# A change to a kernel

A Trainium2 kernel in Tile. Each change is traced through the code before it is run; then its result is given, and at the end why.

## The inputs

From the reference program:

~~~python
D_MODEL = 1024
BATCH = 1
SEQ = 512
DEPTH = 1
N_HEADS = 8
HEAD_DIM = 64
D_ATT = N_HEADS * HEAD_DIM
IDX_HEADS = 8
IDX_DIM = 32
TOPK_MAX = 256
Q_BLOCK = 128
D_RNN = 1024
RNN_BLOCKS = 16
RNN_BW = D_RNN // RNN_BLOCKS
CONV_W = 4
LRU_C = 8.0
D_FF = 2816
EPS = 1e-6
SPLITS = (D_ATT, HEAD_DIM, HEAD_DIM, IDX_HEADS * IDX_DIM, IDX_DIM, IDX_HEADS,
          D_RNN, D_RNN, D_MODEL, D_MODEL)
N_IN = sum(SPLITS)
kernel_name = "hybrid_dsa_rglru_macaron"
_drawn_inputs = setup_inputs
def setup_inputs(seed: int = 0) -> dict:
    key = jax.random.key(seed)
    ks = jax.random.split(key, 24)
    f32 = jnp.float32
    def w(k, shape, fan_in):
        return jax.random.normal(k, shape, f32) * (fan_in ** -0.5)
    def gain(k, shape):
        return 1.0 + 0.01 * jax.random.normal(k, shape, f32)
    u = jax.random.uniform(ks[13], (DEPTH, D_RNN), f32, minval=0.9, maxval=0.999)
    a0 = u ** (1.0 / LRU_C)
    lam = jnp.log(a0) - jnp.log1p(-a0)
    return {
        "x": jax.random.normal(ks[0], (BATCH, SEQ, D_MODEL), f32),
        "ffn1_norm": gain(ks[1], (DEPTH, D_MODEL)),
        "ffn1_wg": w(ks[2], (DEPTH, D_MODEL, D_FF), D_MODEL),
        "ffn1_wu": w(ks[3], (DEPTH, D_MODEL, D_FF), D_MODEL),
        "ffn1_wd": w(ks[4], (DEPTH, D_FF, D_MODEL), D_FF),
        "mix_norm": gain(ks[5], (DEPTH, D_MODEL)),
        "w_in": w(ks[6], (DEPTH, D_MODEL, N_IN), D_MODEL),
        "conv_w": w(ks[7], (DEPTH, CONV_W, D_RNN), CONV_W),
        "conv_b": 0.01 * jax.random.normal(ks[8], (DEPTH, D_RNN), f32),
        "rg_wa": w(ks[9], (DEPTH, RNN_BLOCKS, RNN_BW, RNN_BW), RNN_BW),
        "rg_ba": 0.01 * jax.random.normal(ks[10], (DEPTH, D_RNN), f32),
        "rg_wx": w(ks[11], (DEPTH, RNN_BLOCKS, RNN_BW, RNN_BW), RNN_BW),
        "rg_bx": 0.01 * jax.random.normal(ks[12], (DEPTH, D_RNN), f32),
        "rg_lam": lam,
        "w_att_proj": w(ks[14], (DEPTH, D_ATT, D_MODEL), D_ATT),
        "w_rnn_proj": w(ks[15], (DEPTH, D_RNN, D_MODEL), D_RNN),
        "w_out": w(ks[16], (DEPTH, D_MODEL, D_MODEL), D_MODEL),
        "ffn2_norm": gain(ks[17], (DEPTH, D_MODEL)),
        "ffn2_wg": w(ks[18], (DEPTH, D_MODEL, D_FF), D_MODEL),
        "ffn2_wu": w(ks[19], (DEPTH, D_MODEL, D_FF), D_MODEL),
        "ffn2_wd": w(ks[20], (DEPTH, D_FF, D_MODEL), D_FF),
        "final_norm": gain(ks[21], (D_MODEL,)),
    }
def setup_inputs(seed=0):
    import zlib
    import numpy as np
    out = dict(_drawn_inputs(seed))
    spreads = {}
    factors = {'ffn1_norm': 8.0,
     'mix_norm': 7.183,
     'conv_b': 12.101,
     'rg_ba': 64.0,
     'rg_bx': 64.0,
     'ffn2_norm': 55.463,
     'final_norm': 30.109}
    for name, (base, spread) in spreads.items():
        noise = np.random.default_rng([zlib.crc32(name.encode()), seed]).standard_normal(out[name].shape)
        drawn = base * np.exp(spread * noise) if base else spread * noise
        out[name] = __import__('jax').numpy.asarray(drawn.astype(out[name].dtype))
    for name, factor in factors.items():
        out[name] = (out[name] * factor).astype(out[name].dtype)
    return out
~~~

## The kernel

This version passes the check below. Parts that the changes do not touch are left out, as marked.

~~~python
from contextlib import ExitStack
import numpy as np
import concourse.bass as bass
import concourse.tile as tile
from concourse import mybir
from concourse._compat import with_exitstack
from concourse.masks import make_identity
F32 = mybir.dt.float32
F32R = mybir.dt.float32r
AF = mybir.ActivationFunctionType
ALU = mybir.AluOpType
P = 128
S = 512
D = 1024
KD = D // P
DFF = 2816
KF = DFF // P
NH = 8
HD = 64
TOPK = 128
QB = 128
NQ = S // QB
EPS = 1e-6
NEG = -3.0e38
TAKEN = -3.4e38
SPLIT = -3.2e38
ENGINES = {mybir.EngineType.PE, mybir.EngineType.DVE, mybir.EngineType.Activation, mybir.EngineType.Pool, mybir.EngineType.SP}
CHUNKS = ((0, 7), (7, 14), (14, 22))
EARLY, LATE, SLACK, HEADS = 0.3, 1.0, 1.5, 4
AHEAD = 3
SLACKI = 2.5
GROUP = 2
AS = 3
SLOTS = 60
RAWS = 3
QLAG = 10.0
WARM = 8
HS = S // 2
LEAD = 4
DIRECT = 4
ORDER = """
i0 i1 k0 v0 e0 q0 x0 x1 q1 x2 r1 x3 g0 q2 x4 g1 g2 q3 x5 g3 r2 x6
g4 r3 g5 x7 a0 r4 g6 a1 r5 g7 r6 a2 a3 a4 a5 r7 a6 a7 R0 R1 R2 R3
R4 R5 R6 A0 A1 A2 A3 A4 A5 A6 R7 A7 O0 O1 O2 O3 O4 O5 O6 O7
"""
V_G1, V_GM, V_G2, V_GF = 0, 8, 16, 24
V_CW, V_CB, V_BA, V_BX, V_LAM = 32, 64, 72, 80, 88
NV = 96
class Plan:
    HOP = {"PE": 0.2, "DVE": 0.12, "ACT": 0.12, "POOL": 0.15, "SP": 0.0, "DMA": 0.0}
    SAME = 0.08
    def __init__(self):
        self.clear()
    def clear(self):
        self.time = dict.fromkeys(("PE", "DVE", "ACT", "POOL", "SP", "DMA"), 0.0)
        self.ready, self.read, self.writer, self.table = {}, {}, {}, None
        self.live = {}
    def rewind(self):
        self.time = dict.fromkeys(self.time, 0.0)
        self.ready, self.read, self.writer = {}, {}, {}
    def seen(self, name, by):
        writer = self.writer.get(name)
        if writer is None:
            return -1.0
        return self.ready[name] + ((0.0 if by == "PE" else self.SAME) if writer == by else self.HOP[writer])
    def engine(self, which, engine):
        return Planned(self, which, engine)
    def add(self, which, cost, outs, ins):
        start = self.time[which]
        for i in ins:
            start = max(start, self.seen(i.name, which))
        for o in outs:
            start = max(start, self.ready.get(o.name, -1.0), self.read.get(o.name, -1.0))
        end = self.time[which] = start + cost
        for i in ins:
            self.read[i.name] = max(end, self.read.get(i.name, 0.0))
        for o in outs:
            self.ready[o.name], self.writer[o.name] = end, which
    def copy(self, out, src):
        size = int(np.prod(out.shape)) * 4
        self.add("SP", 0.65, (), (src,))
        if out.shape[0] == P:
            for n in (self.ready, self.read):
                self.time["SP"] = max(self.time["SP"], n.get(out.name, 0.0))
        self.time["DMA"] = max(self.time["DMA"], self.time["SP"]) + size / 3.4e5
        self.writer[out.name] = "DMA"
        self.ready[out.name] = self.read[src.name] = self.time["DMA"] + (3.0 if out.shape[0] == P else QLAG)
    def take(self, tag, tile):
        self.live.setdefault(tag, {})[tile.name] = False
        return tile
    def drop(self, *tiles):
        for held in self.live.values():
            for t in tiles:
                if t.name in held:
                    held[t.name] = True
    def free(self, tag, bufs):
        held, now = self.live.setdefault(tag, {}), self.time["PE"]
        for n in [n for n, dropped in held.items() if dropped and self.read.get(n, 0.0) + 0.2 < now]:
            del held[n]
        return bufs - len(held)
class Planned:
    TABLES = {"Exp": "exp", "Tanh": "exp", "Silu": "silu", "Sqrt": "sqrt", "Sigmoid": "sigmoid"}
    def __init__(self, plan, which, engine):
        self.plan, self.which, self.engine = plan, which, engine
    def cost(self, name, aps, args, summed):
        n = int(np.prod(aps[0].shape[1:]))
        if self.which == "PE":
            if name == "transpose":
                return 0.111
            n = int(np.prod(aps[2].shape[1:]))
            slow = 4 if aps[1].dtype == F32 or n < 256 else 1
            return max(n, 256 if slow == 1 else 128) * slow / 2400 + 0.0133
        if self.which == "ACT":
            table = self.TABLES.get(next((a.name for a in args if isinstance(a, AF)), None))
            held = self.plan.table
            same = not table or table == held or (table == "exp" and "Tanh" in str(args) and held in ("sigmoid", "silu"))
            self.plan.table = held if same else table
            load = 0.0 if same else 1.3
            half = 0.08 * (aps[0].shape[0] < P)
            columns = sum(a.shape[-1] == 1 for a in aps)
            return load + 0.1 + n / 1200 + half + 0.09 * (columns > 0) + 0.06 * (columns > 1) + 0.1 * summed
        if self.which == "DVE":
            fast = name in ("tensor_scalar", "tensor_copy") and all(bass.MemoryType.PSUM not in str(a.space) for a in aps)
            more = 0.06 * any(a.shape[-1] == 1 for a in aps[1:]) + 0.09 * (aps[0].shape[0] < P)
            if name == "max":
                return 0.115 + int(np.prod(aps[1].shape[1:])) / 960
            more += {"match_replace": 0.1, "tensor_tensor_reduce": 0.03, "tensor_tensor_scan": n / 960}.get(name, 0.0)
            return 0.07 + more + n / (1920 if fast else 960)
        return n * {"tensor_scalar": 1.05, "scalar_tensor_tensor": 1.6, "memset": 1.0}.get(name, 2.25) / 1e3
    def dma_start(self, out, src, **kw):
        self.plan.copy(out, src)
        return self.engine.dma_start(out, src, **kw)
    def __getattr__(self, name):
        call = getattr(self.engine, name)
        def emit(*args, **kw):
            given = list(args) + list(kw.values())
            aps = [a for a in given if hasattr(a, "space")]
            outs = aps[:1] + ([kw["accum_out"]] if "accum_out" in kw else [])
            if name == "tensor_tensor_reduce":
                outs.append(args[-1])
            self.plan.add(self.which, self.cost(name, aps, given, "accum_out" in kw), outs, aps[1:])
            return call(*args, **kw)
        return emit
@with_exitstack
def hybrid_kernel(ctx, tc, xt, vec, w1u, w1d, wm, wki, wrg, watt, wrnn, wout, w2u, w2d, out):
    nc = tc.nc
    plan = Plan()
    V, A = plan.engine("DVE", nc.vector), plan.engine("ACT", nc.scalar)
    G, T = plan.engine("POOL", nc.gpsimd), plan.engine("PE", nc.tensor)
    Q = plan.engine("SP", nc.sync)
    const = ctx.enter_context(tc.tile_pool(name="const", bufs=1))
    resid = ctx.enter_context(tc.tile_pool(name="resid", bufs=1))
    big = ctx.enter_context(tc.tile_pool(name="big", bufs=SLOTS))
    ptp = ctx.enter_context(tc.tile_pool(name="ptp", bufs=1))
    raw = ctx.enter_context(tc.tile_pool(name="raw", bufs=RAWS))
    wsp = ctx.enter_context(tc.tile_pool(name="wsp", bufs=3))
    tmp = ctx.enter_context(tc.tile_pool(name="tmp", bufs=4))
    patt = ctx.enter_context(tc.tile_pool(name="patt", bufs=3))
    small = ctx.enter_context(tc.tile_pool(name="small", bufs=4))
    psp = ctx.enter_context(tc.tile_pool(name="psp", bufs=4, space=bass.MemoryType.PSUM))
    f = lambda ap: ap.bitcast(F32)
    cnt = [0]
    moving = {}
    def nm(s):
        cnt[0] += 1
        return f"{s}_{cnt[0]}"
    def slot(dt=F32, name="s"):
        return plan.take("slot", big.tile([P, S], dt, tag="slot", name=nm(name)))
    def work(name="t", cols=S):
        return plan.take("tmp", tmp.tile([P, cols], F32, tag="tmp", name=nm(name)))
    def awork(name="a"):
        return patt.tile([P, S], F32, tag="att", name=nm(name))
    def psum(tag="mm"):
        return psp.tile([P, S], F32, tag=tag, name=nm(tag))
    def psaux():
        return psum("aux")
    vt = const.tile([P, NV], F32, name="vt")
    x = [resid.tile([P, S], F32, name=f"x{k}") for k in range(KD)]
    ident = const.tile([P, P], F32, name="ident")
    mean = const.tile([P, P], F32, name="mean")
    epst = const.tile([P, 1], F32, name="epst")
    acc = resid.tile([P, S], F32, name="acc")
    rstd = resid.tile([P, S], F32, name="rstd")
    def col(base, k):
        return vt[:, base + k:base + k + 1]
    WMAX = KD * P
    def wtiles(cols):
        r = raw.tile([P, WMAX], F32, tag="raw", name=nm("wr"))[:, :cols]
        h = wsp.tile([P, WMAX], F32R, tag="wh", name=nm("wh"))[:, :cols]
        l = wsp.tile([P, WMAX], F32R, tag="wl", name=nm("wl"))[:, :cols]
        return r, h, l
    def wsplit(r, h, l):
        A.activation(h, r, AF.Copy)
        V.tensor_sub(l, r, f(h))
    def wload(src, cols):
        r, h, l = wtiles(cols)
        Q.dma_start(r, src)
        wsplit(r, h, l)
        return h, l
    def mm3(ps, w, c, y, start, stop):
        h, l = w
        yh, yl = y
        T.matmul(ps, h[:, c], yh, start=start, stop=False)
        T.matmul(ps, h[:, c], yl, start=False, stop=False)
        T.matmul(ps, l[:, c], yh, start=False, stop=stop)
    def gemm(ps, w, ys, ks, first=True, last=True, m=P, since=0, upto=None):
        n = len(ks)
        for i, k in list(enumerate(ks))[since:upto]:
            mm3(ps, w, slice(i * m, (i + 1) * m), ys[k], first and i == 0, last and i == n - 1)
    def split(src, h, l):
        A.activation(h, src, AF.Copy)
        V.tensor_sub(l, src, f(h))
    def square(k, sq, E):
        if E is A:
            A.activation(sq, x[k], AF.Square)
        else:
            E.tensor_mul(sq, x[k], x[k])
    def norm_sum(k):
        if k == 0:
            square(k, acc, A)
        else:
            sq = work("sq")
            square(k, sq, A)
            V.tensor_add(acc, acc, sq)
            plan.drop(sq)
    def norm_tile(k, g, sums=True):
        if sums:
            norm_sum(k)
        yh, yl = slot(F32R, "yh"), slot(F32R, "yl")
        A.activation(yh, x[k], AF.Copy, scale=col(g, k))
        V.scalar_tensor_tensor(yl, x[k], col(g, k), f(yh), op0=ALU.mult, op1=ALU.subtract)
        return yh, yl
    def waits(which, *tiles, aux=0, att=0, slots=0, key=None, mm=0, tmps=0):
        return which, tiles, aux, att, slots, key, mm, tmps
    def norm_steps(*sums, blocks=range(NQ)):
        pc, n = psaux(), len(blocks)
        for i, a in enumerate(sums):
            if i:
                yield waits("PE", a)
            for j, b in enumerate(blocks):
                T.matmul(pc[:, j * QB:(j + 1) * QB], a[:, b * QB:(b + 1) * QB], mean, start=i + j == 0,
                         stop=i == len(sums) - 1 and j == n - 1)
        yield waits("ACT", pc)
        sd = small.tile([P, NQ], F32, tag="st", name=nm("sd"))[:, :n]
        A.activation(sd, pc.rearrange("p (b c) -> p b c", c=QB)[:, :n, 0], AF.Sqrt, bias=epst)
        yield waits("DVE", sd)
        rs = small.tile([P, NQ], F32, tag="m8", name=nm("rs"))[:, :n]
        V.reciprocal(rs, sd)
        yield waits("PE", rs)
        pb = psaux()[:, :n * QB]
        for j in range(n):
            T.transpose(pb[:, j * QB:(j + 1) * QB], rs[:, j:j + 1].to_broadcast([P, P]), ident)
        yield waits("ACT", pb)
        A.activation(rstd[:, blocks[0] * QB:(blocks[-1] + 1) * QB], pb, AF.Copy)
    def norm_rest(steps):
        for _ in steps:
            pass
    lo, hi = slice(0, HS), slice(HS, S)
    def moving_operands(g):
        moving.update((n, []) for n in ("n11", "b21", "t2", "t1", "r", "q", "n22"))
        held = []
        for k in ("pth", "ptl"):
            t = ptp.tile([P, NQ * S], F32R, tag=k, name=nm("cm"))
            held.extend(t[:, i * S:(i + 1) * S] for i in range(NQ))
        def rounded(name, src, sign=1.0):
            o = held.pop(0) if len(held) else slot(F32R, "cm")
            moving[name].append(o)
            A.activation(o[:, lo], src, AF.Copy, scale=sign)
            return o, src
        def moved(name, src, soon=False):
            o, _ = rounded(name, src)
            if soon:
                V.tensor_sub(o[:, hi], src, f(o[:, lo]))
                return
            A.activation(o[:, hi], src, AF.Copy, scale=-1.0)
            G.dma_start(o[:, hi], src, accum_op=ALU.add)
        def negated(o, src):
            V.scalar_tensor_tensor(o[:, hi], src, -1.0, f(o[:, lo]), op0=ALU.mult, op1=ALU.subtract)
        for j in range(KD // 2):
            a, b = slot(F32, "ca"), slot(F32, "cb")
            if j % 2 == 0:
                rs, qs = awork("cr"), slot(F32, "cq")
            r, q = (t[:, (lo, hi)[j % 2]] for t in (rs, qs))
            for o, k in ((a, j), (b, j + KD // 2)):
                V.scalar_tensor_tensor(o, x[k], col(g, k), rstd, op0=ALU.mult, op1=ALU.mult)
            n11 = rounded("n11", a[:, lo], -1.0)
            n22 = rounded("n22", b[:, hi], -1.0)
            V.tensor_sub(r, a[:, hi], b[:, hi])
            V.tensor_sub(a[:, hi], a[:, hi], a[:, lo])
            moved("b21", b[:, lo])
            yield
            negated(*n11)
            V.tensor_sub(a[:, lo], b[:, hi], a[:, hi])
            V.tensor_sub(q, b[:, lo], a[:, lo])
            moved("t1", a[:, hi], j == KD // 2 - 1)
            moved("t2", a[:, lo], j == KD // 2 - 1)
            yield
            negated(*n22)
# ... lines 299 to 301 left out
    def ffn_act(pg, pu):
        tg, tu = work("tg"), slot(F32, "h")
        V.tensor_mul(tg, pg, rstd)
        A.activation(tg, tg, AF.Silu)
        V.tensor_mul(tu, pu, rstd)
        V.tensor_mul(tu, tu, tg)
        return tu
    def ffn_up(y, wu, n0, hs, g, waiting=(), given=()):
        H = KD // 2 * P
        f0 = n0 + DIRECT
        count = KF - f0
        ws = []
        direct = [(n, j) for n in range(n0, f0) for j in range(2)]
        raws, split_, sums, gates = list(given), [], [], []
        def fetch():
            if len(raws) < len(direct):
                r = raw.tile([P, WMAX], F32, tag="raw", name=nm("wr"))
                Q.dma_start(r, wu[direct[len(raws)]])
                raws.append(r)
        def prepare_direct():
            r = raws[len(split_)]
            h, l = (wsp.tile([P, WMAX], F32R, tag=t, name=nm(t)) for t in ("wh", "wl"))
            split_.append((h, l))
            A.activation(h, r, AF.Copy)
            yield
            V.tensor_sub(l, r, f(h))
        def results_direct(d):
            n, j = direct[d]
            if j == 0:
                gates.append(work("tg"))
                V.tensor_mul(gates[-1], sums[d], rstd)
                A.activation(gates[-1], gates[-1], AF.Silu)
                yield
            else:
                h = slot(F32, "h")
                V.tensor_mul(h, sums[d], rstd)
                yield
                V.tensor_mul(h, h, gates.pop())
                hs.append(h)
        def together(*steps):
            steps = list(steps)
            while steps:
                for i in list(steps):
                    try:
                        next(i)
                    except StopIteration:
                        steps.remove(i)
        class W:
            pass
        def load(w):
# ... lines 352 to 354 left out
            o.x = raw.tile([P, WMAX], F32, tag="raw", name=nm("wr"))
# ... lines 356 to 372 left out
        def prepare(i):
            p, w = stream[i]
            o = ws[w]
            if i % 2 == 0:
                units.append([wsp.tile([P, WMAX], F32R, tag=t, name=nm(t)) for t in ("wh", "wl")])
# ... lines 378 to 384 left out
            wsplit({1: lambda: o.x[:, :H], 2: lambda: o.x[:, H:], 6: lambda: o.s2, 5: lambda: o.s1, 7: lambda: o.s3,
                    4: lambda: o.a22, 3: lambda: o.s4}[p](), h, l)
        def products(i):
            p, w = stream[i]
            o = ws[w]
            if p == 1:
                o.beta = psum("mm")
            elif p == 2:
                o.p2 = psum("aux")
            elif p == 5:
                o.gamma = psum("aux")
            acc_ = {2: lambda: o.p2, 5: lambda: o.gamma, 3: lambda: o.gamma}.get(p, lambda: o.beta)()[:, lo]
            h, l = (t[:, i % 2 * H:(i % 2 + 1) * H] for t in units[i // 2])
            starts, opens = p in (1, 2, 5), dict(skip_group_check=p not in (1, 2, 5))
            for j in range(KD // 2):
                c = slice(j * P, (j + 1) * P)
                m = moving[{1: "n11", 2: "b21", 6: "t2", 5: "t1", 7: "r", 4: "q", 3: "n22"}[p]][j]
                T.matmul(acc_, h[:, c], m[:, lo], start=starts and j == 0, stop=False, **opens)
                T.matmul(acc_, h[:, c], m[:, hi], start=False, stop=False, **opens)
                T.matmul(acc_, l[:, c], m[:, lo], start=False, stop=j == KD // 2 - 1, **opens)
        def results(i):
            p, w = stream[i]
            o = ws[w]
# ... lines 408 to 435 left out
        with tc.manual_schedule(engines=ENGINES):
# ... lines 437 to 440 left out
            for d, (n, j) in enumerate(direct):
                sums.append(psum(("aux", "mm")[n % 2]))
                if d == 1:
                    norm_rest(norm)
                    hs.extend(ffn_act(*p) for p in waiting)
                gemm(sums[d], split_[d], y, range(KD), last=False, upto=KD // 2)
                steps = [results_direct(d - 1)] if d else []
# ... lines 448 to 483 left out
            results(len(stream) - 1)
    def halve(hs, n):
        if type(hs[n]) is not tuple:
            hh, hl = slot(F32R, "hh"), slot(F32R, "hl")
            split(hs[n], hh, hl)
            hs[n] = hh, hl
    def ffn_down(hs, wd, done, tiles=KD):
        for n in range(tiles):
            po = psum(("mm", "aux")[n % 2])
            if n == 0:
                ws = [wload(wd[n, :, a * P:b * P], (b - a) * P) for a, b in CHUNKS[:2]]
                for k in range(CHUNKS[0][1]):
                    halve(hs, k)
                for i, (a, b) in enumerate(CHUNKS):
                    gemm(po, ws[i], hs, range(a, b), first=a == 0, last=b == KF)
                    if i == 0:
                        a, b = CHUNKS[2]
                        for k in range(CHUNKS[1][0], CHUNKS[1][1]):
                            halve(hs, k)
                        ws.append(wload(wd[n, :, a * P:b * P], (b - a) * P))
                        for k in range(a, b):
                            halve(hs, k)
            else:
                for a, b in CHUNKS:
                    w = wload(wd[n, :, a * P:b * P], (b - a) * P)
                    gemm(po, w, hs, range(a, b), first=a == 0, last=b == KF)
            V.scalar_tensor_tensor(x[n], po, 0.5, x[n], op0=ALU.mult, op1=ALU.add)
            done(n)
# ... lines 512 to 515 left out
    for _ in range(WARM):
        T.matmul(idle_ps[:, :P], mean, mean, start=True, stop=True)
    WS = [wtiles(KD * P) for _ in range(3)]
    WP = [psum() for _ in range(3)]
# ... lines 520 to 522 left out
    warm = small.tile([P, 1], F32, tag="st", name="warm")
    A.activation(warm, epst, AF.Silu)
    CH = 2
# ... lines 526 to 532 left out
    AH = [ptp.tile([P, NQ * S], F32, tag=k, name=nm("ahead")) for k in ("pth", "ptl")]
    AH = [t[:, i * WMAX:(i + 1) * WMAX] for t in AH for i in range(2)]
    for r, src in zip(AH, (w1u[1, 1], w1u[2, 0], w1u[2, 1], w1u[3, 0])):
        Q.dma_start(r, src)
    def given(r):
        h, l = (wsp.tile([P, WMAX], F32R, tag=t, name=nm(t)) for t in ("wh", "wl"))
        wsplit(r, h, l)
        return h, l
# ... lines 541 to 553 left out
    hs = []
# ... lines 555 to 557 left out
    cc = const.tile([P, 8], F32, name="cc")
    lam = vt[:, V_LAM:V_LAM + 8]
    A.activation(z, lam, AF.Abs)
    A.activation(e, z, AF.Exp, scale=-1.0)
    V.tensor_scalar(z, e, 2.0, None, op0=ALU.add)
# ... lines 563 to 571 left out
    V.scalar_tensor_tensor(cc, cc, 2.0, z, op0=ALU.mult, op1=ALU.add)
    V.tensor_scalar(cc, cc, -8.0, None, op0=ALU.mult)
    hb = vt[:, V_BX:V_BX + 8]
    V.tensor_scalar(hb, hb, 0.5, None, op0=ALU.mult)
# ... lines 576 to 578 left out
    def gate_weights(t):
        yield waits("PE", slots=2)
        r, w = slot(F32, "gr")[:, :2 * P], slot(F32R, "gw")
        h, l = w[:, :2 * P], w[:, 2 * P:]
        Q.dma_start(r, wrg[t])
        yield waits("ACT", r)
        A.activation(h, r, AF.Copy)
        yield waits("DVE", h)
        V.tensor_sub(l, r, f(h))
        plan.drop(r)
        rgw[t] = h, l
# ... lines 590 to 593 left out
    AM, ready = {}, set()
    def aux():
        return plan.take("aux", psaux())
    def main():
        return plan.take("mm", psum())
    def att(name):
        return plan.take("att", awork(name))
    def due(item, slack=None):
        if item[0] is None:
            return True
        which, tiles, na, nt, ns, key, nm, nw = item[0]
# ... lines 605 to 616 left out
    def advance(items, item):
        try:
            item[0] = next(item[1])
            return True
        except StopIteration:
            items.remove(item)
            return False
    found = []
    def masks():
        first = slot(F32, "am")
        G.memset(first[:, :QB], 0.0)
        G.affine_select(out=first[:, :QB], in_=first[:, :QB], pattern=[[-1, QB]], base=0,
                        channel_multiplier=1, compare_op=ALU.is_ge, fill=-NEG)
        yield waits("PE", KI, key="KI")
        steps = [(qb, h) for qb in range(1, NQ) for h in range(8)]
        ams, pls, rls = {}, {}, {}
        for n in range(len(steps) + 4):
# ... lines 634 to 662 left out
            if n < len(steps):
                qb, h = steps[n]
                nk = (qb + 1) * QB
                yield waits("PE", QI[h], aux=1, key=h + 1)
                pl = pls[qb, h] = aux()
                T.matmul(pl[:, :nk], QI[h][:, qb * QB:(qb + 1) * QB], KI[:, :nk], start=True, stop=True)
# ... lines 669 to 671 left out
    def top_keys():
        for _ in range(1, NQ):
# ... lines 674 to 678 left out
            for r in range(TOPK // 8):
                m8 = small.tile([P, 8], F32, tag="m8", name=nm("m8"))
# ... lines 681 to 686 left out
    def head(qb, half, j, out, before):
# ... lines 688 to 692 left out
        KH, KL = KV
        vvv = VV[0].rearrange("p (b c) -> p b c", c=P)
        yield waits("PE", QS[h], KL, aux=1)
        sc = aux()
        T.matmul(sc[:, :nw], QS[h][:, qs], KH[:, :nw], start=True, stop=False)
# ... lines 698 to 700 left out
        st = small.tile([P, 4], F32, tag="st", name=nm("st"))
# ... lines 702 to 713 left out
        V.reciprocal(st[:, 2:3], st[:, 1:2])
        yield waits("ACT", st)
        A.activation(pm[:, :nk], pm[:, :nk], AF.Copy, scale=st[:, 2:3])
        yield waits("PE", pm, aux=1)
        pt = aux()
        for b in range(qb + 1):
# ... lines 720 to 722 left out
        if not out:
            out["n"] = 0
            for k in ("pth", "ptl"):
                out[k] = ptp.tile([P, NQ * S], F32R, tag=k, name=nm(k)).rearrange("p (b c) -> p b c", c=S)
# ... lines 727 to 734 left out
        if out["n"] < 4:
            return
        yield waits("PE", ptl, aux=1)
        po = aux()
        for b in range(qb + 1):
            T.matmul(po, vvv[:, b, :], pth[:, b, :], start=b == 0, stop=False)
            T.matmul(po, vvv[:, b, :], ptl[:, b, :], start=False, stop=b == qb)
        if qb == NQ - 1 and half:
            plan.drop(VV[0])
        yield waits("ACT", po, att=1)
        ready.add((qb, half))
        lo = att("lo")
        A.activation(lo[0:64, :], po[64:128, :], AF.Copy)
        yield waits("DVE", lo)
        v4 = lambda ap: ap[0:64, :].rearrange("p (r s c) -> p r s c", r=2, s=2)
        for r in range(2):
# ... lines 751 to 772 left out
    def idle():
        plan.time["PE"] += 3 * S / 2.4e3
        idles.append(1)
        assert len(idles) < 500, [(i[0], i[1]) for i in follow + active]
        tick()
    idles = []
    jobs, lasts = [], {}
    def dense(src, n, ys, then, m=P):
        jobs.append((src, n, ys, then, m))
    def run_jobs():
        raws, ws, begun = [], [], []
        def fetch():
            if len(raws) < len(jobs):
                src, n, _, _, m = jobs[len(raws)][:5]
                t = wtiles(KD * P)
                Q.dma_start(t[0][:, :n * m], src)
                raws.append(t)
        def begin():
            if len(begun) < len(jobs):
                n, m = jobs[len(begun)][1], jobs[len(begun)][4]
                r, h, l = raws[len(begun)]
                if m == P:
                    A.activation(h[:, :n * P], r[:, :n * P], AF.Copy)
                else:
                    v = lambda t, w: t[:, :n * w].rearrange("p (k c) -> p k c", c=w)
                    rv, hv = v(r, m), v(h, P)
                    A.activation(hv[:, :, 0:m], rv, AF.Copy)
                    A.activation(hv[:, :, m:64], rv[:, :, 0:64 - m], AF.Copy)
                begun.append((r, h, l))
        def prepare():
            if len(ws) < len(begun):
                n, m = jobs[len(ws)][1], jobs[len(ws)][4]
                r, h, l = begun[len(ws)]
                if m == P:
                    V.tensor_sub(l[:, :n * P], r[:, :n * P], f(h[:, :n * P]))
                else:
                    v = lambda t, w: t[:, :n * w].rearrange("p (k c) -> p k c", c=w)
                    rv, hv = v(r, m), v(h, P)
                    V.tensor_sub(hv[:, :, 64:64 + m], rv, f(hv[:, :, 0:m]))
                ws.append((h, l))
# ... lines 813 to 847 left out
    wi = const.tile([P, NQ * 8], F32, name="wi")
    KI = slot(F32R, "KI")
    QI = []
    for k in ("pth", "ptl"):
        q = ptp.tile([P, NQ * S], F32R, tag=k, name=nm("QI"))
        QI.extend(q[:, j * S:(j + 1) * S] for j in range(4))
    KV, VV, QS = [], [], []
    gates, ATT, rnn, hrec, RN, SGR, SGA, M, MS, y2 = [], [], [], [], [], [], [], [], [], []
    YN = []
    def index_key(ps):
        yield waits("DVE", rstd, key="norm", tmps=2)
        kw, kl = work("kw"), work("kl")
        V.tensor_mul(kl[:40, :], ps[64:104, :], rstd[64:104, :])
        V.tensor_mul(kw[:40, :], ps[:40, :], rstd[:40, :])
        V.tensor_add(kw[:40, :], kw[:40, :], kl[:40, :])
        plan.drop(ps, kl)
        yield waits("PE", kw, aux=1)
        pw = aux()
        for b in range(NQ):
# ... lines 867 to 875 left out
    def index_query(t):
        def then(ps):
            yield waits("DVE", rstd, key="norm", tmps=1)
            qf = work("qf")
            V.tensor_mul(qf, ps, rstd)
# ... lines 881 to 896 left out
    def normalize():
        yield waits("PE", acc)
        yield from norm_steps(acc)
        ready.add("norm")
        for k in range(KD):
            yield waits("DVE", rstd, tmps=1)
            t = work("yf")
            V.scalar_tensor_tensor(t, x[k], col(V_GM, k), rstd, op0=ALU.mult, op1=ALU.mult)
# ... lines 905 to 911 left out
    def key_value(ps):
        yield waits("DVE", ps, rstd, key="norm", tmps=1)
        kv = work("kv")
        V.tensor_mul(kv, ps, rstd)
        plan.drop(ps)
        yield waits("PE", kv, aux=1, slots=3)
        KH, KL = slot(F32R, "KH"), slot(F32R, "KL")
        KV.extend((KH, KL))
# ... lines 920 to 953 left out
    def recurrent(t):
        def then(ps):
            yield waits("ACT", ps, slots=1)
            xc = slot(F32, "xc")
            A.activation(xc, ps, AF.Identity, scale=col(V_CW + 24, t), bias=col(V_CB, t))
            yield waits("DVE", xc)
            for j in range(3):
                V.scalar_tensor_tensor(xc[:, 3 - j:], ps[:, :S - 3 + j], col(V_CW + 8 * j, t), xc[:, 3 - j:],
                                       op0=ALU.mult, op1=ALU.add)
            plan.drop(ps)
            yield waits("ACT", xc, slots=2)
            xh, xl = slot(F32R, "xh"), slot(F32R, "xl")
            A.activation(xh, xc, AF.Copy)
            yield waits("DVE", xh)
            V.tensor_sub(xl, xc, f(xh))
            while t not in rgw:
                yield waits("SP")
            yield waits("PE", xl, rgw[t][1], mm=2)
            w, pgs = rgw.pop(t), []
            for b in range(2):
                pgs.append(main())
                mm3(pgs[b], w, slice(b * P, (b + 1) * P), (xh, xl), True, True)
            plan.drop(w[0], xh, xl)
            yield waits("ACT", *pgs, slots=2)
            r, i = slot(F32, "r"), slot(F32, "i")
            A.activation(i, pgs[1], AF.Tanh, scale=0.5, bias=hb[:, t:t + 1])
            fn = AF.Identity if t % GROUP < GROUP - 1 else AF.Sigmoid
            A.activation(r, pgs[0], fn, bias=col(V_BA, t))
            plan.drop(*pgs)
            yield waits("DVE", i)
            V.scalar_tensor_tensor(i, i, 1.0, xc, op0=ALU.add, op1=ALU.mult)
            plan.drop(xc)
            gates.append((t, r, i))
# ... lines 987 to 993 left out
            for t_, r, _ in group:
                yield waits("ACT", r, slots=1, tmps=1)
                c = cc[:, t_:t_ + 1]
                th = slot(F32, "th")
                A.activation(th, r, AF.Tanh, scale=c)
                A.activation(r, r, AF.Exp, scale=c)
                a2 = work("a2")
                A.activation(a2, r, AF.Square)
                yield waits("DVE", a2)
                V.scalar_tensor_tensor(th, a2, 1.0, th, op0=ALU.add, op1=ALU.mult)
                plan.drop(a2)
                ths.append(th)
            yield waits("ACT", th)
            for th in ths:
                A.activation(th, th, AF.Sqrt, scale=-1.0)
            for th, (_, r, i) in zip(ths, group):
                yield waits("DVE", i, th)
                V.scalar_tensor_tensor(i, i, 0.5, th, op0=ALU.mult, op1=ALU.mult)
                V.tensor_tensor_scan(th, r, i, 0.0, ALU.mult, ALU.add)
                plan.drop(r, i)
                hrec.append(th)
        return then
    GK, GC = (2 / np.pi) ** 0.5, 0.044715
    def gelu_gate(t):
        def then(ps):
            yield waits("ACT", ps, slots=1, tmps=1)
            ge, gu = slot(F32, "ge"), work("gu")
            A.activation(gu, ps, AF.Square)
            A.activation(ge, ps, AF.Copy)
            plan.drop(ps)
            yield waits("DVE", ge)
            V.scalar_tensor_tensor(gu, gu, 1 / GC, ge, op0=ALU.add, op1=ALU.mult)
            yield waits("ACT", gu)
            A.activation(gu, gu, AF.Tanh, scale=GK * GC)
            yield waits("DVE", gu)
            V.scalar_tensor_tensor(ge, gu, 1.0, ge, op0=ALU.add, op1=ALU.mult)
            plan.drop(gu)
            while len(hrec) <= t:
                yield waits("SP")
            yield waits("DVE", hrec[t])
            V.scalar_tensor_tensor(ge, ge, 0.5, hrec[t], op0=ALU.mult, op1=ALU.mult)
            plan.drop(hrec[t])
            rnn.append(ge)
            if t < KD - 1:
                return
            for ge in rnn:
                yield waits("ACT", ge, slots=2)
                rh, rl = slot(F32R, "rh"), slot(F32R, "rl")
                A.activation(rh, ge, AF.Copy)
                yield waits("DVE", rh)
                V.tensor_sub(rl, ge, f(rh))
                plan.drop(ge)
                RN.append((rh, rl))
        return then
    def merge_gate(SG, early=False):
        def then(ps):
            yield waits("DVE" if early else "ACT", ps, slots=1, **({"key": "norm"} if early else {}))
            sg = slot(F32, "sg")
            SG.append(sg)
            if early:
                V.tensor_mul(sg, ps, rstd)
                yield waits("ACT", sg)
                A.activation(sg, sg, AF.Tanh, scale=0.5)
            else:
                A.activation(sg, ps, AF.Tanh, scale=0.5)
            plan.drop(ps)
        return then
    def merge_rnn(ps):
        m = SGR.pop(0)
        yield waits("DVE", m)
        V.scalar_tensor_tensor(m, m, 1.0, ps, op0=ALU.add, op1=ALU.mult)
        plan.drop(ps)
        M.append(m)
        if len(M) == KD:
            for r in RN:
                plan.drop(*r)
    def merge_att(ps):
        sg = SGA.pop(0)
        yield waits("DVE", sg)
        V.scalar_tensor_tensor(sg, sg, 1.0, ps, op0=ALU.add, op1=ALU.mult)
        plan.drop(ps)
        m = M.pop(0)
# ... lines 1076 to 1078 left out
        mh, ml = slot(F32R, "mh"), slot(F32R, "ml")
        A.activation(mh, sg, AF.Copy)
        yield waits("DVE", mh)
        V.tensor_sub(ml, sg, f(mh))
        plan.drop(sg)
        MS.append((mh, ml))
    def output(t):
        def then(ps):
            V.scalar_tensor_tensor(x[t], ps, 0.5, x[t], op0=ALU.mult, op1=ALU.add)
            plan.drop(ps)
            yield waits("ACT", x[t], slots=2, tmps=1)
            y2.append(norm_tile(t, V_G2))
        return then
    class Late:
        def __init__(self, got):
            self.got = got
        def __getitem__(self, k):
            while len(self.got()) <= k:
                idle()
            return self.got()[k]
    AT = []
    def split_attention():
        while active or todo:
            yield waits("SP")
        for at in ATT:
            yield waits("ACT", at, slots=2)
            h, l = slot(F32R, "ath"), slot(F32R, "atl")
            A.activation(h, at, AF.Copy)
            yield waits("DVE", h)
            V.tensor_sub(l, at, f(h))
            plan.drop(at)
            AT.append((h, l))
    yn = Late(lambda: YN)
    kinds = {
        "i": lambda t: (wm[5 + t], KD, y, index_query(t)),
        "k": lambda t: (wki, KD, y, index_key, 40),
        "v": lambda t: (wm[4], KD, y, key_value),
        "e": lambda t: (wm[31 + t], KD, y, merge_gate(SGR, True)),
        "q": lambda t: (wm[t], KD, yn, query(t)),
        "x": lambda t: (wm[7 + t], KD, yn, recurrent(t)),
        "g": lambda t: (wm[15 + t], KD, yn, gelu_gate(t)),
        "r": lambda t: (wm[31 + t], KD, yn, merge_gate(SGR)),
        "a": lambda t: (wm[23 + t], KD, yn, merge_gate(SGA)),
        "R": lambda t: (wrnn[t], KD, Late(lambda: RN), merge_rnn),
        "A": lambda t: (watt[t], 4, Late(lambda: AT), merge_att),
        "O": lambda t: (wout[t], KD, Late(lambda: MS), output(t)),
    }
    order = ORDER.split()
    for job in order:
        dense(*kinds[job[0]](int(job[1:])))
    order = dict((job, n) for n, job in enumerate(order))
    jobs[0] += (normalize,)
    jobs[order["R1"]] += (split_attention,)
    for t in range(KD):
        jobs[max(0, order[f"x{t}"] - AHEAD)] += (lambda t=t: gate_weights(t),)
    lasts[max(n for job, n in order.items() if job[0] in "ikve")] = y
    lasts[max(n for job, n in order.items() if job[0] in "qxgra")] = YN
    with tc.manual_schedule(engines=ENGINES):
        run_jobs()
    hs = []
    ffn_up(y2, w2u, 0, hs, V_G2)
    def done(n):
        sq = acc if n == 0 else work("sq")
        square(n, sq, A)
        if n:
            V.tensor_add(acc, acc, sq)
        if n % 3 == 2:
            G.tensor_scalar(x[n], x[n], col(V_GF, n), 0.0, op0=ALU.mult, op1=ALU.add)
    ffn_down(hs, w2d, done, KD - 1)
    n, e = KD - 1, x[KD - 1]
    po = psum()
    for a, b in CHUNKS[:-1]:
        w = wload(w2d[n, :, a * P:b * P], (b - a) * P)
        gemm(po, w, hs, range(a, b), first=a == 0, last=b == CHUNKS[-1][0])
    V.scalar_tensor_tensor(e, po, 0.5, e, op0=ALU.mult, op1=ALU.add)
    a, b = CHUNKS[-1]
    w = wload(w2d[n, :, a * P:b * P], (b - a) * P)
    last = work("last")
    halves = [slice(h * S // 2, (h + 1) * S // 2) for h in range(2)]
    steps = []
    for h in range(2):
        steps.append(norm_steps(acc, last, blocks=(2 * h, 2 * h + 1)))
        next(steps[h])
    pos = [psum()[:, :S // 2] for _ in halves]
    def products(h, i, j):
        for k in range(a + i, min(a + j, b)):
            mm3(pos[h], w, slice((k - a) * P, (k - a + 1) * P), [t[:, halves[h]] for t in hs[k]], k == a, k == b - 1)
    def squares(h):
        c = halves[h]
        V.scalar_tensor_tensor(e[:, c], pos[h], 0.5, e[:, c], op0=ALU.mult, op1=ALU.add)
        V.tensor_mul(last[:, c], e[:, c], e[:, c])
    def finish(h, k):
        c = halves[h]
        if k % 2 or k == 0:
            o[h] = slot(F32, "o")
        oc = o[h].rearrange("p (k c) -> p k c", k=2)
        dst = oc[:, 1 - k % 2, :]
        if k % 3 == 2:
            G.tensor_mul(dst, x[k][:, c], rstd[:, c])
        else:
            V.scalar_tensor_tensor(dst, x[k][:, c], col(V_GF, k), rstd[:, c], op0=ALU.mult, op1=ALU.mult)
        if k in (0, KD - 1):
            Q.dma_start(out[k][:, c], dst)
        elif k % 2 == 0:
            Q.dma_start(out[k - 1:k + 1, :, c].rearrange("k p c -> p k c"), oc)
    o = {}
    with tc.manual_schedule(engines=ENGINES):
        products(0, 0, b)
        squares(0)
        products(1, 0, 3)
        next(steps[0])
        next(steps[0])
        next(steps[0])
        products(1, 3, 5)
        next(steps[0])
        norm_rest(steps[0])
        products(1, 5, b)
        finish(0, 0)
        squares(1)
        for k in range(1, 5):
            finish(0, k)
        next(steps[1])
        next(steps[1])
        next(steps[1])
        norm_rest(steps[1])
        for k in range(5, KD):
            finish(0, k)
        for k in range(KD):
            finish(1, k)
def _tiles(w, kt, m=P):
    k, n = w.shape
    return w.reshape(kt, P, n // m, m).transpose(2, 1, 0, 3).reshape(n // m, P, kt * m)
def _cols(v):
    return v.reshape(-1, KD, P).transpose(2, 0, 1).reshape(P, -1)
def _layout(i):
    up = lambda g, u: np.stack([_tiles(g[0], KD), _tiles(u[0], KD)], axis=1)
    down = lambda d: _tiles(d[0], KF)
    w = i["w_in"][0]
    rg = np.zeros((KD, 2, 64, 2, 2, 64), np.float32)
    for n, g in enumerate(("rg_wa", "rg_wx")):
        for b in range(2):
            rg[:, b, :, n, b] = i[g][0].reshape(KD, 2, 64, 64)[:, b]
    rg = rg.reshape(KD, P, 2 * P)
    vec = np.concatenate(
        [_cols(i[n]) for n in ("ffn1_norm", "mix_norm", "ffn2_norm", "final_norm")]
        + [_cols(i["conv_w"][0]), _cols(i["conv_b"][0]), _cols(i["rg_ba"][0]), _cols(i["rg_bx"][0]), _cols(i["rg_lam"][0])], axis=1)
    return {
        "xt": i["x"][0].T.reshape(KD, P, S),
        "vec": vec,
        "w1u": up(i["ffn1_wg"], i["ffn1_wu"]),
        "w1d": down(i["ffn1_wd"]),
        "wm": _tiles(np.concatenate([w[:, :896], w[:, 936:]], axis=1), KD),
        "wki": _tiles(w[:, 896:936], KD, 40)[0],
        "wrg": rg,
        "watt": _tiles(i["w_att_proj"][0], 4),
        "wrnn": _tiles(i["w_rnn_proj"][0], KD),
        "wout": _tiles(i["w_out"][0], KD),
        "w2u": up(i["ffn2_wg"], i["ffn2_wu"]),
        "w2d": down(i["ffn2_wd"]),
    }
def kernel(**inputs):
    import concourse.bacc as bacc
    from concourse.bass_utils import run_bass_kernel_spmd as run
    arrays = {k: np.ascontiguousarray(v) for k, v in _layout({k: np.asarray(v) for k, v in inputs.items()}).items()}
    nc = bacc.Bacc("TRN2", target_bir_lowering=False, num_devices=1)
    args = [nc.dram_tensor(k, v.shape, mybir.dt.from_np(v.dtype), kind="ExternalInput").ap() for k, v in arrays.items()]
    args.append(nc.dram_tensor("out", (KD, P, S), F32, kind="ExternalOutput").ap())
    with tile.TileContext(nc) as tc:
        hybrid_kernel(tc, *args)
    r = run(nc, [arrays], core_ids=[0])
    return np.ascontiguousarray(r.results[0]["out"].reshape(D, S).T)[None]
~~~

## The check

Each version is built for the chip and then run in the instruction-level simulator with its race detector on. The run must end, and the outputs must be finite and agree with the reference within bounds. A version can fail by a data race, a semaphore race, a deadlock, NaN or inf, wrong values, a read of memory that it has not written, or a refusal by the build. The simulator fills memory that was never written with NaN and refuses most reads of bytes that still belong to an earlier tile. Tile gives a tile its slot at its first write; tiles of one tag take their slots in the order in which the code first writes them, while other ready work may be reordered; a deadlock over slots is found when the kernel is built.

## Change 1, to the kernel above

~~~diff
--- before.py
+++ after.py
@@ -37,6 +37,7 @@
 WARM = 8
 HS = S // 2
 LEAD = 4
+APART = 10
 DIRECT = 4
 ORDER = """
 i0 i1 k0 v0 e0 q0 x0 x1 q1 x2 r1 x3 g0 q2 x4 g1 g2 q3 x5 g3 r2 x6
@@ -142,8 +143,10 @@
             return call(*args, **kw)
         return emit
 @with_exitstack
-def hybrid_kernel(ctx, tc, xt, vec, w1u, w1d, wm, wki, wrg, watt, wrnn, wout, w2u, w2d, out):
+def hybrid_kernel(ctx, tc, xt, vec, w1u, w1d, wm, wki, wrg, watt, wrnn, wout, w2u, w2d, both):
     nc = tc.nc
+    out = both[0].rearrange("(k p c) -> k p c", k=KD, p=P)
+    turned_out = both[1].rearrange("(j p c) -> j p c", j=2, p=P)
     plan = Plan()
     V, A = plan.engine("DVE", nc.vector), plan.engine("ACT", nc.scalar)
     G, T = plan.engine("POOL", nc.gpsimd), plan.engine("PE", nc.tensor)
@@ -1142,69 +1145,80 @@
         square(n, sq, A)
         if n:
             V.tensor_add(acc, acc, sq)
-        if n % 3 == 2:
-            G.tensor_scalar(x[n], x[n], col(V_GF, n), 0.0, op0=ALU.mult, op1=ALU.add)
+        A.activation(x[n], x[n], AF.Copy, scale=col(V_GF, n))
     ffn_down(hs, w2d, done, KD - 1)
     n, e = KD - 1, x[KD - 1]
-    po = psum()
-    for a, b in CHUNKS[:-1]:
-        w = wload(w2d[n, :, a * P:b * P], (b - a) * P)
-        gemm(po, w, hs, range(a, b), first=a == 0, last=b == CHUNKS[-1][0])
+    po, ws = psum(), []
+    for a, b in CHUNKS:
+        ws += [(wload(w2d[n, :, a * P:b * P], (b - a) * P), i) for i in range(b - a)]
+    for k in range(APART):
+        w, i = ws[k]
+        mm3(po, w, slice(i * P, (i + 1) * P), hs[k], k == 0, k == APART - 1)
     V.scalar_tensor_tensor(e, po, 0.5, e, op0=ALU.mult, op1=ALU.add)
-    a, b = CHUNKS[-1]
-    w = wload(w2d[n, :, a * P:b * P], (b - a) * P)
-    last = work("last")
-    halves = [slice(h * S // 2, (h + 1) * S // 2) for h in range(2)]
-    steps = []
-    for h in range(2):
-        steps.append(norm_steps(acc, last, blocks=(2 * h, 2 * h + 1)))
-        next(steps[h])
-    pos = [psum()[:, :S // 2] for _ in halves]
-    def products(h, i, j):
-        for k in range(a + i, min(a + j, b)):
-            mm3(pos[h], w, slice((k - a) * P, (k - a + 1) * P), [t[:, halves[h]] for t in hs[k]], k == a, k == b - 1)
-    def squares(h):
-        c = halves[h]
-        V.scalar_tensor_tensor(e[:, c], pos[h], 0.5, e[:, c], op0=ALU.mult, op1=ALU.add)
+    last, scaled = work("last"), work("eg")
+    steps = norm_steps(acc, last, blocks=(0, 1))
+    next(steps)
+    pc = psaux()
+    for j in range(2):
+        T.matmul(pc[:, j * QB:(j + 1) * QB], acc[:, (2 + j) * QB:(3 + j) * QB], mean, start=j == 0, stop=False)
+    pos = [psum()[:, :HS] for _ in range(2)]
+    def products(h, a, b):
+        for k in range(a, b):
+            w, i = ws[k]
+            mm3(pos[h], w, slice(i * P, (i + 1) * P), [t[:, (lo, hi)[h]] for t in hs[k]], k == APART, k == KF - 1)
+    def squares(c, ps):
+        V.scalar_tensor_tensor(e[:, c], ps, 0.5, e[:, c], op0=ALU.mult, op1=ALU.add)
         V.tensor_mul(last[:, c], e[:, c], e[:, c])
-    def finish(h, k):
-        c = halves[h]
+    def finish(k):
         if k % 2 or k == 0:
-            o[h] = slot(F32, "o")
-        oc = o[h].rearrange("p (k c) -> p k c", k=2)
+            o.append(slot(F32, "o"))
+        oc = o[-1].rearrange("p (k c) -> p k c", k=2)
         dst = oc[:, 1 - k % 2, :]
-        if k % 3 == 2:
-            G.tensor_mul(dst, x[k][:, c], rstd[:, c])
+        if k < KD - 1:
+            V.tensor_mul(dst, x[k][:, lo], rstd[:, lo])
         else:
-            V.scalar_tensor_tensor(dst, x[k][:, c], col(V_GF, k), rstd[:, c], op0=ALU.mult, op1=ALU.mult)
+            V.scalar_tensor_tensor(dst, x[k][:, lo], col(V_GF, k), rstd[:, lo], op0=ALU.mult, op1=ALU.mult)
         if k in (0, KD - 1):
-            Q.dma_start(out[k][:, c], dst)
+            Q.dma_start(out[k], dst)
         elif k % 2 == 0:
-            Q.dma_start(out[k - 1:k + 1, :, c].rearrange("k p c -> p k c"), oc)
-    o = {}
+            Q.dma_start(out[k - 1:k + 1].rearrange("k p c -> p k c"), oc)
+    turned = {}
+    def turn(k, j, src):
+        if k % 4 == 0:
+            turned[j, k // 4] = psum(("mm", "aux")[j == 1 and k == 4])
+        T.transpose(turned[j, k // 4][:, k % 4 * QB:(k % 4 + 1) * QB], src[:, (2 + j) * QB:(3 + j) * QB], ident)
+    o = []
     with tc.manual_schedule(engines=ENGINES):
-        products(0, 0, b)
-        squares(0)
-        products(1, 0, 3)
-        next(steps[0])
-        next(steps[0])
-        next(steps[0])
-        products(1, 3, 5)
-        next(steps[0])
-        norm_rest(steps[0])
-        products(1, 5, b)
-        finish(0, 0)
-        squares(1)
-        for k in range(1, 5):
-            finish(0, k)
-        next(steps[1])
-        next(steps[1])
-        next(steps[1])
-        norm_rest(steps[1])
-        for k in range(5, KD):
-            finish(0, k)
-        for k in range(KD):
-            finish(1, k)
+        products(0, APART, KF)
+        squares(lo, pos[0])
+        products(1, APART, APART + 3)
+        for _ in range(3):
+            next(steps)
+        products(1, APART + 3, APART + 5)
+        norm_rest(steps)
+        products(1, APART + 5, KF)
+        for k in range(KD - 3):
+            finish(k)
+        squares(hi, pos[1])
+        A.activation(scaled[:, hi], e[:, hi], AF.Copy, scale=col(V_GF, n))
+        for k, j in [(k, j) for j in range(2) for k in range(KD - 1)]:
+            if (k, j) == (3, 1):
+                for i in range(2):
+                    T.matmul(pc[:, i * QB:(i + 1) * QB], last[:, (2 + i) * QB:(3 + i) * QB], mean, start=False, stop=i == 1)
+            turn(k, j, x[k])
+        for j in range(2):
+            turn(n, j, scaled)
+        sd, rs = (small.tile([P, NQ], F32, tag=t, name=nm("sd"))[:, :2] for t in ("st", "m8"))
+        A.activation(sd, pc.rearrange("p (b c) -> p b c", c=QB)[:, :2, 0], AF.Sqrt, bias=epst)
+        V.reciprocal(rs, sd)
+        ot = [slot(F32, "ot") for _ in range(4)]
+        for j in range(2):
+            V.tensor_scalar(ot[2 * j], turned[j, 0], rs[:, j:j + 1], None, op0=ALU.mult)
+            A.activation(ot[2 * j + 1], turned[j, 1], AF.Copy, scale=rs[:, j:j + 1])
+            for i in range(2):
+                Q.dma_start(turned_out[j, :, i * S:(i + 1) * S], ot[2 * j + i])
+        for k in range(KD - 3, KD):
+            finish(k)
 def _tiles(w, kt, m=P):
     k, n = w.shape
     return w.reshape(kt, P, n // m, m).transpose(2, 1, 0, 3).reshape(n // m, P, kt * m)
@@ -1242,8 +1256,9 @@
     arrays = {k: np.ascontiguousarray(v) for k, v in _layout({k: np.asarray(v) for k, v in inputs.items()}).items()}
     nc = bacc.Bacc("TRN2", target_bir_lowering=False, num_devices=1)
     args = [nc.dram_tensor(k, v.shape, mybir.dt.from_np(v.dtype), kind="ExternalInput").ap() for k, v in arrays.items()]
-    args.append(nc.dram_tensor("out", (KD, P, S), F32, kind="ExternalOutput").ap())
+    args.append(nc.dram_tensor("out", (2, D * S // 2), F32, kind="ExternalOutput").ap())
     with tile.TileContext(nc) as tc:
         hybrid_kernel(tc, *args)
     r = run(nc, [arrays], core_ids=[0])
-    return np.ascontiguousarray(r.results[0]["out"].reshape(D, S).T)[None]
+    first, second = r.results[0]["out"].reshape(2, D * S // 2)
+    return np.concatenate([first.reshape(D, HS).T, second.reshape(HS, D)])[None]
~~~

### Trace

1. The diff, hunk by hunk.
 - `APART = 10` is a new constant.
 - The signature takes `both`; `out` and `turned_out` are DRAM views of its two rows.
 - `done` now scales `x[n]` in place on ScalarE for every n.
 - The tail changes its weight loads (`raw`, `wh`, `wl`, each with 3 slots), the PSUM tiles `po`, `pc`, `pos`, `turned` (tags `mm` and `aux`, 4 slots each), the `tmp` tiles `last` and `scaled`, and the `slot` tiles `o` and `ot`.
 - The manual block is rewritten with transposes, a split normalisation and new stores.
 - The host shape becomes `(2, D * S // 2)`, with a concatenation of the two halves.

2. DRAM views. `both[0]` holds 1024*256 = 262144 elements, and `k=8, p=128, c=256` gives 262144. `turned_out` has j=2, p=128, c=1024, which is also 262144. The store `out[k]` is [128,256], and `dst = oc[:, 1 - k % 2, :]` is [128,256]. The host reads `first.reshape(D, HS).T` for tokens 0..255. It reads `second.reshape(HS, D)` for tokens 256..511, whose row j*128+p matches `turned_out[j, p]`. The shapes and layout agree.

3. `done`. Does scaling `x[n]` spoil the sum of squares? `square(n, sq, A)` reads `x[n]` before `A.activation(x[n], x[n], AF.Copy, scale=col(V_GF, n))`, and Tile tracks that write-after-read. n runs 0..6, because `ffn_down(hs, w2d, done, KD - 1)` stops there. `finish` therefore omits the gain for k < 7 and applies it for k = 7, while `scaled` carries it for the second half. The gain is applied once everywhere.

4. Weight loads, the quoted line:
 `ws += [(wload(w2d[n, :, a * P:b * P], (b - a) * P), i) for i in range(b - a)]`.
 How often does `wload` run? It stands in the element expression of the comprehension, so Python evaluates it for every i. Chunk (0,7) calls it 7 times, (7,14) 7 times and (14,22) 8 times, 22 calls in all. Each call makes a new `raw`, `wh` and `wl` tile through `wtiles`. A reading in which one load serves a whole chunk would need the call outside the comprehension, and it is not. The entry `ws[k]` holds its own tile pair, of which only column block i is used. The values would be right; the question is slots.

5. Slots for the loads. `wsp` is `tc.tile_pool(name="wsp", bufs=3)`, so `wh` and `wl` each have three slots for 22 tiles. Tiles are first written in code order: tile 3 can be written only after tile 0, 1 or 2 is released, and a release waits for every reader of the tile.
 For k = 0..9 the only reader is `mm3(po, w, ..., hs[k], ...)`. These matmuls stand outside a manual schedule, so ready work may move ahead of waiting loads: the matmul for tile 0 becomes ready after load 0, runs and frees its slot for load 3. The middle trip, k = 5, goes likewise. This stretch can drain, and no cycle lies there.

6. Slots for k = 10..21. These twelve tiles are each read twice, once by `products(0, APART, KF)` and once by the three `products(1, ...)` calls. Both lie inside `tc.manual_schedule(engines=ENGINES)`, where `ENGINES` includes PE, and the calls fix the order there.
 First trips on PE: `products(0, ...)` takes k = 10, 11, 12 using tiles 10, 11, 12, which fill the three `wh` slots. At k = 13 it needs `ws[13]`, whose `A.activation(h, r, AF.Copy)` needs a free `wh` slot. Tile 10 is not free, because `products(1, APART, APART + 3)` still has to read it. That call follows the whole of `products(0, APART, KF)`, k = 21 included. Tiles 11 and 12 have the same pending reader.
 So load 13 waits for `products(1)` at k = 10, that waits in PE order for `products(0)` at k = 13, and that waits for load 13. The cycle closes.

7. Could something release the slots otherwise? If the builder instead requires all work before the block to be placed first, loads 13..21 come before any reader of tile 10 at all, and they block still earlier. If loads stream into the block, step 6 applies. `raw` is free sooner, since only `wsplit` reads it, but `wh` and `wl` are the scarce tags. Nothing else reads or replaces these tiles, and two pending passes over twelve tiles cannot fit three slots.

8. PSUM. The `mm` order is `po`, `pos[0]`, `pos[1]`, `turned[0,0]`, `turned[0,1]`, `turned[1,0]`. The fifth can reuse the slot of `po`, read by the first `V.scalar_tensor_tensor(e, po, ...)`, and the sixth that of `pos[0]`, read by `squares(lo, pos[0])` ahead of it. The `aux` tiles are the generator's `pc`, the new `pc`, `pb` and `turned[1,1]`: four. No fault appears here.

9. The new `pc` group. `start=j == 0` clears the bits of the whole bank, the second block overwrites where bits are clear, and the later pair with `start=False` adds. This is the flag behaviour that the Trainium skill's PSUM page describes. No other matmul opens a group in that bank, since live tiles have separate banks.

10. Generator and transposes. The first `next(steps)` does the `acc` matmuls; the following three do the `last` matmuls, the square root and the reciprocal; `norm_rest(steps)` writes `rstd[:, 0:256]`, which `finish` reads. `last[:, lo]` is written by `squares(lo, ...)` before it is read. `scaled[:, hi]` is written before `turn(n, j, scaled)`, which reads only columns 256..511. `rs[:, j:j + 1]` is per token, matching the token partitions of `turned`. These pieces are sound.

11. Weighing. The one fault found is the load per comprehension element: twelve doubly read weight tiles against `bufs=3`, with both readers in a fixed PE order. It does not depend on timing, and the build itself looks for such a cycle over slots, so it is met before any value is computed. The forecast is a deadlock at build over `wh`/`wl`.

Verdict before the run: it deadlocks (chance of passing: 4 in 100).

### Result

The version deadlocked.

~~~text
DeadlockException: Deadlock detected!
Tile wh_1910_10865 (needed by I-10868, InstActivation from kernel.py::143) is waiting for a slot of tag 'wh' of pool 'wsp' (bufs=3); all of that tag's slots are held by wh_1901_10847, wh_1904_10853, wh_1907_10859.
Tile wr_1918_10882 (needed by I-10885, InstDMACopy from kernel.py::133) is waiting for a slot of tag 'raw' of pool 'raw' (bufs=3); all of that tag's slots are held by wr_1909_10864, wr_1912_10870, wr_1915_10876.
If the tiles on a line above must be live at the same time, raise bufs= for their tag or give some of them another tag.
  line 1260, in kernel: with tile.TileContext(nc) as tc:
~~~

## Trying a fix

Step 6 found this. `wh_1910` is the fourth load of the stalled run, refused while `wh_1901`, `wh_1904` and `wh_1907` hold all three `wsp` slots; `wr_1918` then queues behind `wr_1909`, `wr_1912` and `wr_1915`, whose splits wait too. Each chunk needs one load, shared by its entries.

~~~diff
--- before.py
+++ after.py
@@ -1151,5 +1151,6 @@
     po, ws = psum(), []
     for a, b in CHUNKS:
-        ws += [(wload(w2d[n, :, a * P:b * P], (b - a) * P), i) for i in range(b - a)]
+        w = wload(w2d[n, :, a * P:b * P], (b - a) * P)
+        ws += [(w, i) for i in range(b - a)]
     for k in range(APART):
         w, i = ws[k]
~~~

Three chunks now make three loads, so `raw`, `wh` and `wl` each need three tiles against three slots. Their slots come from earlier `ffn_down` loads, whose readers are already ahead. No later load waits for `products(1, ...)`. Chunk (7, 14) serves both `po` and the block, which is only a longer life. The remaining risk is a fault in the new tail that the deadlock hid; its PSUM counts, `slot` use and layouts recount soundly. Chance of passing: 88 in 100.

The patched version passed the check.

The run confirms that three shared loads remove the deadlock and that nothing in the new tail fails the check; the patched version was not run on a chip. The patch cures the fault and gives up no part of the change. Reading each block for both halves before the next would also free slots, but would give up finishing `products(0, ...)` first. No run tested the hunks alone.

## Why change 1 failed

The rule is that tiles which one pass of a fixed engine order reads in full before a later pass reads any of them again need their slots together: here twelve against `bufs=3`. It follows from PE's order in the manual block and the stated slot behaviour of Tile. Before the change, `w = wload(...)` ran once per chunk, and `products` for both halves read one tile pair.

On a chip. The build stops while the instructions are being ordered, so no program exists and nothing reaches a chip.

The trace in hindsight. The forecast was right, by the right cause. Step 6 decided it, resting on the count of 22 loads in step 4. One detail is false: steps 5, 6 and 7 count only the matmuls as readers of these tiles, but `V.tensor_sub(l, r, f(h))` in `wsplit` reads each `wh` tile too; the cycle stands without it. Step 7's conditional about a builder that places all earlier work first was a guess, and the runs do not decide it. The message names `wh` and `raw`, not `wl`. The clean findings on PSUM, `done`, and the views in steps 2, 3, 8, 9 and 10 stand in the patched version, which passed.

To carry over. When a load call moves into a comprehension, count its calls; then compare tiles with readers in two passes of a manually ordered engine against the tag's `bufs`.
